# A change to a kernel

A Trainium2 kernel in raw Bass for eight cores. Each change is traced through the code before it is run; then its result is given, and at the end why.

## The inputs

From the reference program:

~~~python
D_MODEL = 1024
BATCH = 8
SEQ = 2048
DEPTH = 4
DEC_BATCH = 128
DEC_SEQ = 4
N_MIXERS = 3
N_A = (DEPTH + 2) // 3
N_B = (DEPTH + 1) // 3
N_C = DEPTH // 3
EPS = 1e-6
CHUNK = 128
D_SGU = D_MODEL
HEADS_A = 8
HD_A = D_SGU // HEADS_A
D_RNN = D_MODEL
HEADS_B = 16
HD_B = D_RNN // HEADS_B
CONV_W = 4
LRU_C = 8.0
D_S5 = D_MODEL
GROUP_C = 16
G_C = D_S5 // GROUP_C
P_C = 64
D_FF = 4 * D_MODEL
def setup_inputs(seed: int = 0) -> dict:
    key = jax.random.key(seed)
    ks = list(jax.random.split(key, 40))
    f32 = jnp.float32
    def nrm(idx, shape, scale):
        return jax.random.normal(ks[idx], shape, f32) * scale
    u_lam = jax.random.uniform(ks[20], (N_B, D_RNN), f32, minval=0.9, maxval=0.999)
    s_lam = u_lam ** (1.0 / LRU_C)
    lam = jnp.log(s_lam) - jnp.log1p(-s_lam)
    lam_im = jnp.broadcast_to(jnp.pi * jnp.arange(P_C, dtype=f32), (N_C, G_C, P_C)) + nrm(25, (N_C, G_C, P_C), 0.01)
    log_dt = jax.random.uniform(ks[26], (N_C, G_C), f32, minval=math.log(1e-3), maxval=math.log(1e-1))
    return {
        'x_prompt': nrm(0, (BATCH, SEQ, D_MODEL), 1.0),
        'x_sample': nrm(1, (DEC_BATCH, DEC_SEQ, D_MODEL), 1.0),
        'state_rglru_conv': nrm(2, (N_B, DEC_BATCH, CONV_W - 1, D_RNN), 1.0),
        'state_rglru_h': nrm(3, (N_B, DEC_BATCH, D_RNN), 0.5),
        'state_s5_re': nrm(4, (N_C, DEC_BATCH, G_C, P_C), 0.5),
        'state_s5_im': nrm(5, (N_C, DEC_BATCH, G_C, P_C), 0.5),
        'norm_mix': 1.0 + nrm(6, (DEPTH, D_MODEL), 0.01),
        'norm_ffn': 1.0 + nrm(7, (DEPTH, D_MODEL), 0.01),
        'norm_f': 1.0 + nrm(8, (D_MODEL,), 0.01),
        'w_ff1': nrm(9, (DEPTH, D_MODEL, D_FF), D_MODEL ** -0.5),
        'w_ff2': nrm(10, (DEPTH, D_FF, D_MODEL), D_FF ** -0.5),
        'w_in_a': nrm(11, (N_A, D_MODEL, 2 * D_SGU), D_MODEL ** -0.5),
        'sgu_g': 1.0 + nrm(12, (N_A, D_SGU), 0.01),
        'w_s': nrm(13, (N_A, HEADS_A, CHUNK, CHUNK), CHUNK ** -0.5),
        'b_s': 1.0 + nrm(14, (N_A, HEADS_A, CHUNK), 0.01),
        'w_out_a': nrm(15, (N_A, D_SGU, D_MODEL), D_SGU ** -0.5),
        'w_in_b': nrm(16, (N_B, D_MODEL, 2 * D_RNN), D_MODEL ** -0.5),
        'conv_w': nrm(17, (N_B, CONV_W, D_RNN), CONV_W ** -0.5),
        'conv_b': nrm(18, (N_B, D_RNN), 0.01),
        'w_a': nrm(19, (N_B, HEADS_B, HD_B, HD_B), HD_B ** -0.5),
        'b_a': nrm(21, (N_B, D_RNN), 0.01),
        'w_x': nrm(22, (N_B, HEADS_B, HD_B, HD_B), HD_B ** -0.5),
        'b_x': nrm(23, (N_B, D_RNN), 0.01),
        'lam': lam,
        'w_out_b': nrm(24, (N_B, D_RNN, D_MODEL), D_RNN ** -0.5),
        'w_in_c': nrm(27, (N_C, D_MODEL, D_S5), D_MODEL ** -0.5),
        'lam_re': -0.5 + nrm(28, (N_C, G_C, P_C), 0.01),
        'lam_im': lam_im,
        'log_dt': log_dt,
        'b_re': nrm(29, (N_C, G_C, P_C, GROUP_C), (2.0 * GROUP_C) ** -0.5),
        'b_im': nrm(30, (N_C, G_C, P_C, GROUP_C), (2.0 * GROUP_C) ** -0.5),
        'c_re': nrm(31, (N_C, G_C, GROUP_C, P_C), (2.0 * P_C) ** -0.5),
        'c_im': nrm(32, (N_C, G_C, GROUP_C, P_C), (2.0 * P_C) ** -0.5),
        'd_skip': nrm(33, (N_C, D_S5), 0.5),
        'w_glu': nrm(34, (N_C, D_S5, 2 * D_MODEL), D_S5 ** -0.5),
    }
~~~

## The kernel

This version passes the check below. Parts that the changes do not touch are left out, as marked.

~~~python
import numpy as np
import concourse.bass as bass
import concourse.mybir as mybir
from concourse.bass_utils import run_bass_kernel_spmd
F32 = mybir.dt.float32
BF16 = mybir.dt.bfloat16
I32 = mybir.dt.int32
AF = mybir.ActivationFunctionType
ALU = mybir.AluOpType
AXX = mybir.AxisListType.X
NCORES = 8
D = 1024
# ... lines 13 to 17 left out
TILES = [(0, 512), (512, 512), (1024, 512), (1536, 512), (2048, 64)]
# ... lines 19 to 29 stand in the diff
for _s in STAGES:
    A0[_s], D0[_s], M0[_s] = _a, _d, _m
    _a, _d, _m = _a + JOBS[KIND[_s]][0], _d + JOBS[KIND[_s]][1], _m + JOBS[KIND[_s]][2]
# ... lines 33 to 38 stand in the diff
    return A0["ffn%d" % l] + (min(9 * t + 10, 45) if q == 0 else 45 + 40 * (q - 1) + 8 * t + 8) + between
# ... lines 40 to 43 left out
    for i, st in enumerate(STEPS):
# ... lines 45 to 59 left out
    before = A0["mix1"] + norms + 4 * k
    half = 2 if k < RG else 1
    return before + half if what == "x" else before + 2 * half
def build():
    nc = bass.Bass("TRN2", target_bir_lowering=False)
    pe, act, dve, pool, sp = nc.tensor, nc.scalar, nc.vector, nc.gpsimd, nc.sync
    def din(name, shape):
        return nc.dram_tensor(name, list(shape), F32, kind="ExternalInput").ap()
    def dout(name, shape):
        return nc.dram_tensor(name, list(shape), F32, kind="ExternalOutput").ap()
    I = {}
    for nm, shp in [("xp", [NP, D]), ("xs", [NS, D]), ("st_conv", [NSEQ * 3, D]), ("st_h", [NSEQ, D]),
                    ("st_re", [NSEQ, 4096]), ("st_im", [NSEQ, 4096]),
                    ("norm_mix", [4, D]), ("norm_ffn", [4, D]), ("norm_f", [D]),
                    ("w_ff1", [4, D, 4 * D]), ("w_ff2", [4, 4 * D, D]),
                    ("w_in_a", [2, D, 2 * D]), ("sgu_g", [2, D]), ("w_s", [2, 8, 128, 128]), ("b_s", [2, 8, 128]),
                    ("w_out_a", [2, D, D]), ("w_in_b", [1, D, 2 * D]), ("conv_w", [1, 4, D]), ("conv_b", [1, D]),
# ... lines 77 to 82 left out
        I[nm] = din(nm, shp)
    O = {}
    for nm, shp in [("y_p", [NP, D]), ("y_s", [NS, D]), ("v_s", [2, NS, D]), ("conv_p", [3, D]), ("h_p", [D]),
                    ("conv_s", [NSEQ * 3, D]), ("h_s", [NSEQ, D]), ("sre_p", [4096]), ("sim_p", [4096]),
                    ("sre_s", [NSEQ, 4096]), ("sim_s", [NSEQ, 4096])]:
        O[nm] = dout(nm, shp)
    x = nc.alloc_sbuf_tensor("x", [128, 8, NT], F32)
    W_at = (nc.sbuf_base + 63) // 64 * 64
# ... lines 91 to 93 left out
    onesb = nc.alloc_sbuf_tensor("onesb", [128, 128], BF16)
    identb = nc.alloc_sbuf_tensor("identb", [128, 128], BF16)
# ... lines 96 to 105 stand in the diff
    rs = [nc.alloc_sbuf_tensor("rs%d" % i, [128, 512], F32) for i in range(2)]
    ps = nc.alloc_psum_tensor("ps", [128, 8, 512], F32)
    region = (nc.sbuf_base + 63) // 64 * 64
    class Layout:
        def __init__(self):
            self.at = region
        def __call__(self, name, shape, dt):
            size = 2 if dt == BF16 else 4
            t = nc.alloc_sbuf_tensor_at(name, list(shape), dt, offset=self.at)
            self.at += (int(np.prod(shape[1:])) * size + 63) // 64 * 64
            assert self.at <= nc.sbuf_usable_end, name
            return t
    sem = nc.alloc_semaphore
# ... lines 119 to 125 stand in the diff
    s_act, s_dve = sem("s_act"), sem("s_dve")
    NCONST = 13
    class Ring:
        def __init__(self, first, full, free, size=4):
            self.first, self.full, self.free, self.size, self.k = first, full, free, size, 0
        def fill(self, n=1):
            if self.k + n > self.size:
                pe.wait_ge(self.free, self.k + n - self.size)
            bank = self.first + self.k % self.size
            self.k += n
            return bank
        def take(self, eng, n=1):
            eng.wait_ge(self.full, self.k + n)
            bank = self.first + self.k % self.size
            self.k += n
            return bank
    class Steps:
# ... lines 143 to 150 left out
        def seq(self, ins):
            self(ins)
            self.wait()
    def small(eng, out, in_, s):
        with nc.allow_non_contiguous_dma(reason="small parameters"):
            eng.dma_start(out=out, in_=in_).then_inc(s, 16)
# ... lines 157 to 166 stand in the diff
    f_rl = [lay("rl%d" % i, [128, 512], F32) for i in range(2)]
    s_h = sem("s_h")
    lay = Layout()
# ... lines 170 to 187 left out
    CHUNKS = [(t, ch, min(TILES[t][1], 128)) for t in range(5) for ch in range(max(1, TILES[t][1] // 128))]
    lay = Layout()
# ... lines 190 to 201 left out
    r_a = lay("ra", [128, 2, 2, 512], F32)
    r_im = lay("im", [128, 2, 512], F32)
    r_xe = lay("xext", [128, 2, 528], F32)
# ... lines 205 to 211 stand in the diff
        half = 2 if k < RG else 1
# ... lines 213 to 253 left out
    lay = Layout()
# ... lines 255 to 293 left out
    def ktw(c, d):
# ... lines 295 to 302 stand in the diff
        if kind == 0:
            wblocks += [I["w_in_a"][j, :, 0:1024], I["w_in_a"][j, :, 1024:2048], I["w_out_a"][j]]
# ... lines 305 to 310 left out
    def block_read(k):
        l, i = divmod(k, 11)
        st = "mix%d" % l
        if i >= 3:
# ... lines 315 to 321 stand in the diff
    def w_ready(k):
        pe.wait_ge(s_w[k % 4], 32 * (k // 4 + 1))
        return W[:, k % 4]
    def pool_weights(first, last):
        for k in range(first, last):
            if k >= 4:
                s, v = block_read(k - 4)
                pool.wait_ge(s, v)
            if k == 25:
                pool.wait_ge(s_sp, 8)
                pool.wait_ge(a_full, s5_a("y", 7))
            src = wblocks[k].rearrange("(kc p) f -> p kc f", p=128)
# ... lines 334 to 341 stand in the diff
        pool.memset(onesf[:], 1.0).then_inc(s_const, 1)
        pool.memset(onesb[:], 1.0).then_inc(s_const, 1)
        pool.wait_ge(s_const, 2)
        pool.affine_select(ident[:], onesf[:], pattern=[[-1, 128]], compare_op=ALU.is_equal, fill=0.0, base=0,
                           channel_multiplier=1).then_inc(s_const, 1)
        pool.affine_select(tril[:], onesf[:], pattern=[[1, 128]], compare_op=ALU.is_ge, fill=0.0, base=0,
                           channel_multiplier=-1).then_inc(s_const, 1)
        pool.affine_select(mask[:], onesf[:, 0:8], pattern=[[-16, 8]], compare_op=ALU.is_ge, fill=0.0, base=0,
                           channel_multiplier=1).then_inc(s_const, 1)
        pool.wait_ge(s_const, 5)
        pool.affine_select(mask[:], mask[:], pattern=[[16, 8]], compare_op=ALU.is_ge, fill=0.0, base=15,
                           channel_multiplier=-1).then_inc(s_const, 1)
# ... lines 354 to 361 stand in the diff
        for wt, nm in [(r_Wa, "w_a"), (r_Wx, "w_x")]:
            srcv = I[nm][0].rearrange("(c h2) i j -> h2 i c j", h2=2)
            for h2 in range(2):
                with nc.allow_non_contiguous_dma(reason="block diagonal"):
                    pool.dma_start(out=wt[64 * h2:64 * h2 + 64, :, 64 * h2:64 * h2 + 64],
                                   in_=srcv[h2]).then_inc(s_rw, 16)
# ... lines 368 to 385 stand in the diff
        sp.sem_inc(s_stage, 1)
    def sp_ffn(st):
        begin(sp, st)
        sp.sem_inc(s_stage, 1)
# ... lines 390 to 392 left out
        sp.dma_start(out=p_raw[:, 0, :], in_=I["lam_re"][0].rearrange("g p -> (g p)").rearrange("(k q) -> k q", q=128)).then_inc(s_pl, 16)
        sp.dma_start(out=p_raw[:, 1, :], in_=I["lam_im"][0].rearrange("g p -> (g p)").rearrange("(k q) -> k q", q=128)).then_inc(s_pl, 16)
        sp.dma_start(out=p_raw[:8, 3, :], in_=I["d_skip"][0].rearrange("(c p) -> c p", p=128)).then_inc(s_pl, 16)
# ... lines 396 to 420 left out
        sp.dma_start(out=r_stin[0][:48, :], in_=I["st_conv"][:, :]).then_inc(s_rst, 16)
        sp.dma_start(out=r_stin[1][:16, :], in_=I["st_h"][:, :]).then_inc(s_rst, 16)
# ... lines 423 to 428 left out
        sp.dma_start(out=O["conv_s"], in_=r_stin[0][:48, :]).then_inc(s_rdma, 16)
        sp.wait_ge(ry_free, rg_out(3, 7) + 4)
        sp.dma_start(out=O["h_s"], in_=r_stin[1][:16, :]).then_inc(s_rdma, 16)
        sp.wait_ge(s_rdma, 96)
        sp.sem_inc(s_stage, 1)
    def sp_s5():
        begin(sp, "mix2")
        sp.dma_start(out=c_sin[:], in_=I["st_re"][:, :]).then_inc(s_x0d, 16)
        sp.wait_ge(a_full, s5_a("x0", 0))
        sp.dma_start(out=c_sin[:], in_=I["st_im"][:, :]).then_inc(s_x0d, 16)
# ... lines 439 to 449 left out
        with nc.allow_non_contiguous_dma(reason="state out"):
            for ri, nm in enumerate(["sre_p", "sim_p"]):
                sp.dma_start(out=O[nm].rearrange("(k q) -> q k", q=128), in_=c_Xp[:, ri]).then_inc(s_sod, 16)
        for ri, nm in enumerate(["sre_s", "sim_s"]):
            sp.wait_ge(d_free, D0["mix2"] + (64 if ri == 0 else 80))
            sp.dma_start(out=O[nm], in_=c_so[:]).then_inc(s_sod, 16)
# ... lines 456 to 474 stand in the diff
        sp_prep(1)
        sp_s5()
        sp_ffn("ffn2")
# ... lines 478 to 490 stand in the diff
    def out_a(b):
        return A0["out"] + min(b // 4 + 2, 5) + b + 1
    def pe_program():
        A, Dr = Ring(0, a_full, a_free), Ring(4, d_full, d_free)
# ... lines 495 to 499 left out
        def turn(bank, col0, in_ap, rows, cols):
            return pe.transpose(ps[:cols, bank, col0:col0 + rows], in_ap, ident[:rows, :rows])
        def norm(m, n):
            pe.wait_ge(s_sq, m + 1)
            bk = A.fill()
            acc(ps[:, bk, :n], [(onesb[:, :], sq[:, c, :n]) for c in range(8)], a_full)
        def out_proj(n, Wo, yb, first=0, last=8):
# ... lines 507 to 523 stand in the diff
            for ri in range(2):
                ins = turn(bk, 128 * ri, p_cdup[:, ri].rearrange("p d q -> p (d q)"), 128, 128)
            ins.then_inc(d_full, 1)
# ... lines 527 to 546 left out
        def ffn(l):
# ... lines 548 to 582 left out
            pe.drain().then_inc(s_stage, 1)
        def sgu(l, j):
# ... lines 585 to 600 stand in the diff
                        a_full)
            def mix(t, ch):
# ... lines 603 to 609 stand in the diff
                pm = ps[:, bk:bk + 2, :].rearrange("p b f -> p (b f)")
# ... lines 611 to 614 left out
                ins.then_inc(d_full, 2)
# ... lines 616 to 621 stand in the diff
            pe.wait_ge(s_gw, 16 * (j + 1))
            for hh in range(2):
                bk = Dr.fill()
# ... lines 625 to 634 stand in the diff
# ... lines 635 to 640 left out
                if t < 3:
                    v(t + 1, 2)
                    v(t + 1, 3)
# ... lines 644 to 649 stand in the diff
        def rg():
            st, wb0 = "mix1", 11
# ... lines 652 to 833 left out
        def out():
# ... lines 835 to 838 left out
            for t in range(5):
# ... lines 840 to 843 left out
                rows = min(w, 128)
                for bi in range(max(1, w // 128)):
                    for R, hh in ((A, 0), (Dr, 1)):
                        bk = R.fill()
# ... lines 848 to 855 stand in the diff
        ffn(1)
# ... lines 857 to 863 left out
    def act_program():
        A = Ring(0, a_full, a_free)
        own = Steps(act, s_act)
# ... lines 867 to 871 left out
        def norm_sq(t0, n):
            act.activation(out=sq[:, :, :n], in_=x[:, :, t0:t0 + n], func=AF.Square).then_inc(s_sq, 1)
        def norm_rt(m, n):
# ... lines 875 to 878 left out
            act.activation(out=rs[m % 2][:, :n], in_=ps[:, bk, :n], func=AF.Ln, scale=1.0 / D,
# ... lines 880 to 893 stand in the diff
# ... lines 894 to 901 left out
        def ffn(l):
# ... lines 903 to 939 left out
            act.drain().then_inc(s_stage, 1)
        def sgu(l, j):
            st = "mix%d" % l
# ... lines 943 to 957 stand in the diff
                                       func=AF.Gelu).then_inc(a_free, 1)
                    act.wait_ge(a_free, A.k)
                    if i >= 4:
                        act.wait_ge(s_vb, 17 * j + i - 3)
                    act.activation(out=g_vb[ch][:cn, :], in_=vgf[i % 2][:cn, :], func=AF.Square,
                                   accum_out=g_ss[:cn, ch, 0:1]).then_inc(s_vsq, 1)
            def u(t):
# ... lines 965 to 968 left out
# ... lines 969 to 993 stand in the diff
                    return [(s, 2 * (k % 4) + s, slice(0, 512)) for s in range(2)]
                return [(0, c, slice(64 * c, 64 * c + 64)) for c in range(8)]
            def xext(k):
# ... lines 997 to 1002 left out
                else:
                    banks[k] = [A.take(act)]
                    xe = r_xe[:].rearrange("p s n -> p (s n)")[:, 0:896].rearrange("p (b j) -> p b j", j=7)
                    act.activation(out=xe[:, :, 3:7], in_=ps[:, banks[k][0], :].rearrange("p (b j) -> p b j", j=4), func=AF.Copy)
            def tap(k):
                if k >= 2:
# ... lines 1009 to 1015 stand in the diff
                for s in range(2 if k < RG else 1):
                    bk = A.take(act)
                    act.activation(out=r_gate[:, k % 2, s, :], in_=ps[:, bk, :], func=AF.Gelu).then_inc(a_free, 1)
            def tanhs(k):
                if k == 0:
                    act.wait_ge(s_pc, 5)
                for dst, col in ((r_a[:, k % 2], 1), (r_im, 2)):
                    if col == 2 and k > 0:
                        act.wait_ge(s_bx, k)
                    for s, c, cols in chunks(k):
# ... lines 1026 to 1032 stand in the diff
                n = 2 if k < RG else 1
                im = r_im[:, 0:n, :]
# ... lines 1035 to 1047 stand in the diff
            norm_rt(M0[st], 512)
# ... lines 1049 to 1131 left out
        def out():
# ... lines 1133 to 1136 left out
            for t in range(5):
# ... lines 1138 to 1141 left out
                rows = min(w, 128)
# ... lines 1143 to 1153 stand in the diff
        ffn(1)
# ... lines 1155 to 1159 left out
    def dve_program():
        Dr = Ring(4, d_full, d_free)
        own = Steps(dve, s_dve)
        seq = own.seq
# ... lines 1164 to 1169 left out
        def resid(t, first=0, last=8):
            t0, w = TILES[t]
            for oc in range(first, last):
                bk = Dr.take(dve)
# ... lines 1174 to 1184 stand in the diff
            own(dve.tensor_tensor(out, a, b, ALU.add))
# ... lines 1186 to 1406 left out
        def sgu(l, j):
# ... lines 1408 to 1410 left out
            vgf = [g_vg[0][:], g_wsn[:].rearrange("p g t -> p (g t)")]
# ... lines 1412 to 1417 stand in the diff
                dve.wait_ge(s_vsq, 17 * j + i + 1)
                dve.tensor_scalar(g_ss[:cn, ch, 1:2], g_ss[:cn, ch, 0:1], 1.0 / D, EPS, ALU.mult, ALU.add).then_inc(s_ms, 1)
            def v(t, ch):
                i, cn = index[t, ch], min(TILES[t][1], 128)
                dve.wait_ge(s_pw, 17 * j + i + 1)
                if t == 4:
                    dve.scalar_tensor_tensor(vgf[1][:cn, :], vgf[0][:cn, :], g_ss[:cn, ch, 2:3], g_sgg[:cn, :], ALU.mult,
                                             ALU.mult).then_inc(s_vf, 1)
                dve.scalar_tensor_tensor(g_vb[ch][:cn, :], vgf[i % 2][:cn, :], g_ss[:cn, ch, 2:3], g_sgg[:cn, :], ALU.mult,
                                         ALU.mult).then_inc(s_vb, 1)
            def y(t, ch):
# ... lines 1429 to 1435 left out
                else:
                    ins = dve.tensor_tensor(g_tmp[:, :, :cn].rearrange("p g (b t) -> p g b t", t=4),
                                            pm.rearrange("p g (b t) -> p g b t", t=4),
# ... lines 1439 to 1455 stand in the diff
                v(0, ch)
            norm_t(1)
            dve.wait_ge(s_gwS, 256 * (j + 1))
# ... lines 1459 to 1464 stand in the diff
                mean(t + 1, 0)
# ... lines 1466 to 1473 left out
                resid(t, 0, 4)
# ... lines 1475 to 1480 stand in the diff
            y(3, 2)
# ... lines 1482 to 1487 left out
        def rg():
# ... lines 1489 to 1495 left out
            TT, STT = dve.tensor_tensor, dve.scalar_tensor_tensor
# ... lines 1497 to 1501 left out
            def sums(t, first, last):
                t0, w = TILES[t]
                for oc in range(first, last):
                    bk = Y.take(dve)
# ... lines 1506 to 1516 stand in the diff
                    if k >= 1:
# ... lines 1518 to 1520 left out
                    dve.wait_ge(a_free, rg_a("x", k))
                    own(dve.tensor_copy(r_halo[:, c:c + 2, :], r_xe[:, :, 512:515]))
                    for j in range(3):
                        for s in range(2):
# ... lines 1525 to 1531 stand in the diff
                    dve.wait_ge(s_xcb, k)
                    own(dve.tensor_copy(xe[:, :, 0:3], r_halo_s[:].rearrange("p c (b j) -> p (c b) j", j=3)))
                    own.wait()
                    dve.wait_ge(a_free, rg_a("x", k))
                    dve.tensor_copy(r_convs_o[:].rearrange("p c (b j) -> p (c b) j", j=3), xe[:, :, 4:7]).then_inc(s_co, 1)
                    for j in range(3):
                        if j > 0:
                            own.wait(own.n - 7)
                        for c in range(8):
# ... lines 1541 to 1547 stand in the diff
                    dve.wait_ge(ri_full, rg_ri("i", k - 1))
                dve.tensor_copy(dst, src).then_inc(s_xcb, 1)
            def gated_input(k):
                n = 2 if k < RG else 1
                xc, im = r_xc[:, k % 2, 0:n, :], r_im[:, 0:n, :]
# ... lines 1553 to 1595 left out
            def states_out(si, rows):
                for hh in range(2):
                    bk = Y.take(dve)
# ... lines 1599 to 1605 stand in the diff
                gated_input(k)
# ... lines 1607 to 1629 left out
        def s5():
            st = "mix2"
            begin(dve, st)
            TT = dve.tensor_tensor
# ... lines 1634 to 1724 left out
        def out():
# ... lines 1726 to 1733 left out
            for t in range(5):
# ... lines 1735 to 1737 left out
                rows = min(w, 128)
# ... lines 1739 to 1749 stand in the diff
        ffn(1)
# ... lines 1751 to 1769 left out
    for nm in ["norm_mix", "norm_ffn", "norm_f", "w_ff1", "w_ff2", "w_in_a", "sgu_g", "w_s", "b_s", "w_out_a",
               "w_in_b", "conv_w", "conv_b", "w_a", "b_a", "w_x", "b_x", "lam", "w_out_b", "w_in_c",
               "lam_re", "lam_im", "log_dt", "b_re", "b_im", "c_re", "c_im", "d_skip", "w_glu"]:
        shared[nm] = f(inputs[nm])
    xp = f(inputs["x_prompt"]); xs = f(inputs["x_sample"])
# ... lines 1775 to 1802 left out
~~~

## The check

Each version is built for the chip and then run in the instruction-level simulator with its race detector on. The run must end, and the outputs must be finite and agree with the reference within bounds. A version can fail by a data race, a semaphore race, a deadlock, NaN or inf, wrong values, a read of memory that it has not written, or a refusal by the build. The simulator fills memory that was never written with NaN and refuses most reads of bytes that still belong to an earlier tile.

## Change 1, to the kernel above

~~~diff
--- before.py
+++ after.py
@@ -19,11 +19,11 @@
 EL = 8
 NB = NP // EL
 NBS = NB + NSEQ
-STAGES = ["load", "mix0", "ffn0", "mix1", "ffn1", "mix2", "ffn2", "mix3", "ffn3", "out"]
-JOBS = {"load": (18, 16, 0), "sgu": (79, 76, 5), "ffn": (165, 160, 5), "prep": (174, 168, 5),
+STAGES = ["mix0", "ffn0", "mix1", "ffn1", "mix2", "ffn2", "mix3", "ffn3", "out"]
+JOBS = {"first": (98, 92, 5), "sgu": (79, 76, 5), "ffn": (165, 160, 5), "prep": (174, 168, 5),
         "rg": (71, 0, 5), "s5": (167, 88, 5),
         "out": (22, 17, 5)}
-KIND = {"load": "load", "mix0": "sgu", "mix1": "rg", "mix2": "s5", "mix3": "sgu", "out": "out",
+KIND = {"mix0": "first", "mix1": "rg", "mix2": "s5", "mix3": "sgu", "out": "out",
         "ffn0": "prep", "ffn1": "prep", "ffn2": "ffn", "ffn3": "ffn"}
 A0, D0, M0 = {}, {}, {}
 _a = _d = _m = 0
@@ -33,6 +33,10 @@
 A_END, D_END = _a, _d
 STAGE_NO = {s: i for i, s in enumerate(STAGES)}
 STEPS = [(3, 4), (5, 6), (8, 9), (10, 11)]
+def sgu_a(j, base, t):
+    return A0["mix%d" % (3 * j)] + base + ([9, 13, 19, 19, 19][t] if j == 0 else 0)
+def load_d(b):
+    return D0["mix0"] + [0, 2, 2, 18][b // 4] + b + 1
 def ff1_job(l, q, t):
     m = 5 * q + t
     between = (m >= 1) + 2 * sum(n2 + 2 <= m for n1, n2 in STEPS) if l < 2 else 0
@@ -96,10 +100,11 @@
     mask = nc.alloc_sbuf_tensor("mask", [128, 8], F32)
     tril = nc.alloc_sbuf_tensor("tril", [128, 128], F32)
     cst = nc.alloc_sbuf_tensor("cst", [128, 8], F32)
-    gmix = nc.alloc_sbuf_tensor("gmix", [128, 4, 8], F32)
-    gffn = nc.alloc_sbuf_tensor("gffn", [128, 4, 8], F32)
-    gfin = nc.alloc_sbuf_tensor("gfin", [128, 8], F32)
-    r_convw = nc.alloc_sbuf_tensor("convw", [128, 8, 4], F32)
+    gains = nc.alloc_sbuf_tensor("gains", [128, 72], F32)
+    gmix = gains[:, 0:32].rearrange("p (l c) -> p l c", l=4)
+    gffn = gains[:, 32:64].rearrange("p (l c) -> p l c", l=4)
+    gfin = gains[:, 64:72]
+    r_convw = nc.alloc_sbuf_tensor("convw", [128, 4, 8], F32)
     r_pc = nc.alloc_sbuf_tensor("pc", [128, 8, 8], F32)
     sq_at = (nc.sbuf_base + 63) // 64 * 64
     sq = nc.alloc_sbuf_tensor("sq", [128, 8, 512], BF16)
@@ -119,7 +124,7 @@
     a_full, a_free = sem("a_full"), sem("a_free")
     d_full, d_free = sem("d_full"), sem("d_free")
     s_const = sem("s_const")
-    s_gain = sem("s_gain")
+    s_par = sem("s_par")
     s_w = [sem("s_w%d" % i) for i in range(4)]
     s_stage = sem("s_stage")
     s_sq, s_rs, s_xn = sem("s_sq"), sem("s_rs"), sem("s_xn")
@@ -157,10 +162,12 @@
     def begin(eng, stage):
         if STAGE_NO[stage] > 0:
             eng.wait_ge(s_stage, 4 * STAGE_NO[stage])
-    lay = Layout()
-    xin = [lay("xin%d" % i, [128, 1024], F32) for i in range(6)]
-    s_xin = [sem("s_xin%d" % i) for i in range(6)]
-    BLOCKS = [(b, 128 if b < 16 else 64) for b in range(17)]
+    xin = [nc.alloc_sbuf_tensor_at("xin%d" % i, [128, 1024], F32, offset=W_at + 3 * 16384 + 4096 * i) for i in range(4)]
+    s_xin = [sem("s_xin%d" % i) for i in range(4)]
+    rows0 = nc.alloc_sbuf_tensor_at("rows0", [72, 128], F32, offset=sq_at)
+    rows1 = nc.alloc_sbuf_tensor_at("rows1", [64, 128], F32, offset=sq_at + 512)
+    def blocks(t):
+        return [(b, 128) for b in range(4 * t, 4 * t + 4)] if t < 4 else [(16, 64)]
     lay = Layout()
     f_xn = lay("xn_all", [128, 8, NT], BF16)
     f_hb = [lay("hb%d" % i, [128, 8, 512], BF16) for i in range(2)]
@@ -205,7 +212,7 @@
     r_xcb = lay("xcb", [128, 2, 512], BF16)
     r_stin = [nc.alloc_sbuf_tensor_at("stin%d" % i, [64, 1024], F32, offset=sq_at + 4096 * i) for i in range(2)]
     ri_full, ri_free, ry_full, ry_free = sem("ri_full"), sem("ri_free"), sem("ry_full"), sem("ry_free")
-    s_rp, s_rst, s_rw, s_rz = sem("s_rp"), sem("s_rst"), sem("s_rw"), sem("s_rz")
+    s_rst, s_rw, s_rz = sem("s_rst"), sem("s_rw"), sem("s_rz")
     s_pc, s_xcb, s_P, s_m, s_bx, s_yb = sem("s_pc"), sem("s_xcb"), sem("s_P"), sem("s_m"), sem("s_bx"), sem("s_yb")
     s_rdma, s_hx, s_co, s_ho = sem("s_rdma"), sem("s_hx"), sem("s_co"), sem("s_ho")
     def rg_ri(what, k):
@@ -295,8 +302,8 @@
         return c_wt[c % 2][:, 4096 + 128 * d:4096 + 128 * (d + 1)]
     lay = Layout()
     o_xf = [lay("xf%d" % i, [128, 8, 512], F32) for i in range(2)]
-    o_yo = [lay("yo%d" % i, [128, 1024], F32) for i in range(2)]
-    s_yo = [sem("s_yo%d" % i) for i in range(2)]
+    o_yo = [lay("yo%d" % i, [128, 1024], F32) for i in range(6)]
+    s_yo = [sem("s_yo%d" % i) for i in range(6)]
     wblocks = []
     for l in range(4):
         kind, j = l % 3, l // 3
@@ -315,7 +322,7 @@
             q, second = divmod(i - 3, 2)
             return (d_full, ff2_job(l, 5 * q + 4)) if second else (a_full, ff1_job(l, q, 4))
         if l % 3 == 0:
-            return [(a_full, A0[st] + 79), (a_full, A0[st] + 71), (d_full, D0[st] + 76)][i]
+            return [(a_full, sgu_a(l // 3, 79, 4)), (a_full, sgu_a(l // 3, 71, 4)), (d_full, D0[st] + (92 if l == 0 else 76))][i]
         if l % 3 == 1:
             return [(a_full, rg_a("gate", RG)), (a_full, rg_a("x", RG)), (ry_full, rg_out(4, 7))][i]
         return [(a_full, s5_a("u", 4)), (d_full, s5_gate(39)), (a_full, s5_a("gate", 39))][i]
@@ -334,8 +341,8 @@
             for hh in range(2):
                 pool.dma_start(out=W[:, k % 4, 4 * hh:4 * hh + 4, :],
                                in_=src[:, 4 * hh:4 * hh + 4, :]).then_inc(s_w[k % 4], 16)
-    def pool_sgu(j):
-        for i, (t, ch, cn) in enumerate(CHUNKS):
+    def pool_sgu(j, first=0, last=17):
+        for i, (t, ch, cn) in list(enumerate(CHUNKS))[first:last]:
             pool.wait_ge(s_ms, 17 * j + i + 1)
             pool.tensor_tensor(g_ss[:cn, ch, 2:3], g_ss[:cn, ch, 1:2], cst[:cn, 3:4], ALU.pow).then_inc(s_pw, 1)
     def pool_program():
@@ -354,8 +361,16 @@
         pool.tensor_copy(identb[:], ident[:]).then_inc(s_const, 1)
         for i, v in enumerate([EPS, 1.0, 0.0, -0.5, 1.0 + 2.0 ** -23, float(np.log(0.5))]):
             pool.memset(cst[:, i:i + 1], v).then_inc(s_const, 1)
-        pool_weights(0, 4)
-        pool_sgu(0)
+        pool_weights(1, 2)
+        pool.wait_ge(s_w[1], 32)
+        pool_weights(0, 1)
+        pool.wait_ge(s_w[0], 32)
+        pool_weights(2, 3)
+        pool_sgu(0, 0, 8)
+        pool.wait_ge(a_full, A0["mix0"] + 54)
+        pool.wait_ge(d_full, load_d(15))
+        pool_weights(3, 4)
+        pool_sgu(0, 8)
         pool_weights(4, 15)
         begin(pool, "mix1")
         pool.wait_ge(s_rz, 1)
@@ -368,18 +383,41 @@
         pool_weights(15, 37)
         pool_sgu(1)
         pool_weights(37, 44)
+    def load_block(b, rows):
+        if b >= 4:
+            sp.wait_ge(d_full, load_d(b - 4))
+        src = I["xp"][b * 128:(b + 1) * 128, :] if b < 16 else I["xs"][:, :]
+        sp.dma_start(out=xin[b % 4][:rows, :], in_=src).then_inc(s_xin[b % 4], 16)
     def sp_sgu(st, j):
         begin(sp, st)
+        if j == 0:
+            for b, rows in blocks(0):
+                load_block(b, rows)
+            for out, src in [(rows0[0:32, :], I["norm_mix"].rearrange("l (c p) -> (l c) p", p=128)),
+                             (rows0[32:64, :], I["norm_ffn"].rearrange("l (c p) -> (l c) p", p=128)),
+                             (rows0[64:72, :], I["norm_f"].rearrange("(c p) -> c p", p=128)),
+                             (rows1[0:32, :], I["conv_w"][0].rearrange("k (c p) -> (k c) p", p=128))]:
+                sp.dma_start(out=out, in_=src).then_inc(s_par, 16)
+            for i, nm in enumerate(["conv_b", "b_a", "b_x", "lam"]):
+                sp.dma_start(out=rows1[32 + 8 * i:40 + 8 * i, :],
+                             in_=I[nm][0].rearrange("(c p) -> c p", p=128)).then_inc(s_par, 16)
         small(sp, g_sgg[:], I["sgu_g"][j].partition_broadcast(128), s_gp)
         small(sp, g_bs[:].rearrange("p g t -> p (g t)"), I["b_s"][j].rearrange("g t -> (g t)").partition_broadcast(128),
               s_gp)
         sp.dma_start(out=g_wsn[:], in_=I["w_s"][j].rearrange("g t s -> t g s")).then_inc(s_gw, 16)
         for g_ in range(8):
             small(sp, g_w4[:, g_, :], I["w_s"][j, g_, 0:4, 0:4].rearrange("t s -> s t"), s_gw4)
+        if j == 0:
+            for b, rows in blocks(1):
+                load_block(b, rows)
         sp.wait_ge(s_gw4, 128 * (j + 1))
         sp.wait_ge(s_gz, j + 1)
         for b_ in range(NSEQ):
             sp.dma_start(out=g_wS32[4 * b_:4 * b_ + 4, :, 4 * b_:4 * b_ + 4], in_=g_w4[:]).then_inc(s_gwS, 16)
+        if j == 0:
+            for t in range(2, 5):
+                for b, rows in blocks(t):
+                    load_block(b, rows)
         sp.wait_ge(s_vf, j + 1)
         sp.dma_start(out=O["v_s"][j], in_=g_vg[1][:64].rearrange("p g t -> p (g t)")).then_inc(s_vout, 16)
         sp.wait_ge(s_vout, 16 * (j + 1))
@@ -456,19 +494,6 @@
             sp.wait_ge(s_sod, 32 + 16 * (ri + 1))
         sp.sem_inc(s_stage, 1)
     def sp_program():
-        small(sp, gmix[:], I["norm_mix"].rearrange("l (c p) -> p l c", p=128), s_gain)
-        small(sp, gffn[:], I["norm_ffn"].rearrange("l (c p) -> p l c", p=128), s_gain)
-        small(sp, gfin[:], I["norm_f"].rearrange("(c p) -> p c", p=128), s_gain)
-        for k in range(4):
-            small(sp, r_convw[:, :, k], I["conv_w"][0, k].rearrange("(c p) -> p c", p=128), s_rp)
-        for idx, nm in enumerate(["conv_b", "b_a", "b_x", "lam"]):
-            small(sp, r_pc[:, :, idx], I[nm][0].rearrange("(c p) -> p c", p=128), s_rp)
-        for b, rows in BLOCKS:
-            if b >= 6:
-                sp.wait_ge(d_full, b - 5)
-            src = I["xp"][b * 128:(b + 1) * 128, :] if b < 16 else I["xs"][:, :]
-            sp.dma_start(out=xin[b % 6][:rows, :], in_=src).then_inc(s_xin[b % 6], 16)
-        sp.sem_inc(s_stage, 1)
         sp_sgu("mix0", 0)
         sp_prep(0)
         sp_rg()
@@ -478,13 +503,13 @@
         sp_sgu("mix3", 1)
         sp_ffn("ffn3")
         begin(sp, "out")
-        for b, rows in BLOCKS:
+        for b, rows in [(b, 128 if b < 16 else 64) for b in range(17)]:
             sp.wait_ge(a_free, out_a(b))
             sp.wait_ge(d_free, D0["out"] + b + 1)
             dst = O["y_p"][b * 128:(b + 1) * 128, :] if b < 16 else O["y_s"][:, :]
-            sp.dma_start(out=dst, in_=o_yo[b % 2][:rows, :]).then_inc(s_yo[b % 2], 16)
-        sp.wait_ge(s_yo[0], 16 * 9)
-        sp.wait_ge(s_yo[1], 16 * 8)
+            sp.dma_start(out=dst, in_=o_yo[b % 6][:rows, :]).then_inc(s_yo[b % 6], 16)
+        for i in range(6):
+            sp.wait_ge(s_yo[i], 16 * (3 if i < 5 else 2))
         sp.wait_ge(s_sod, 64)
         sp.wait_ge(s_rdma, 96)
         sp.wait_ge(s_vout, 32)
@@ -507,17 +532,22 @@
             for oc in range(first, last):
                 bk = Dr.fill()
                 acc(ps[:, bk, :n], [(Wo[:, fc, oc * 128:(oc + 1) * 128], yb[:, fc, :n]) for fc in range(8)], d_full)
-        def load():
-            pe.wait_ge(s_const, NCONST)
-            for b, rows in BLOCKS:
-                pe.wait_ge(s_xin[b % 6], 16 * (b // 6 + 1))
+        def load(t):
+            for b, rows in blocks(t):
+                pe.wait_ge(s_xin[b % 4], 16 * (b // 4 + 1))
                 for hh in range(2):
                     R = A if hh == 0 or b == 16 else Dr
                     bk = R.fill()
                     for j_ in range(4):
                         c = 4 * hh + j_
-                        ins = turn(bk, j_ * 128, xin[b % 6][:rows, c * 128:(c + 1) * 128], rows, 128)
+                        ins = turn(bk, j_ * 128, xin[b % 4][:rows, c * 128:(c + 1) * 128], rows, 128)
                     ins.then_inc(R.full, 1)
+                assert b == 16 or Dr.k == load_d(b)
+        def params():
+            pe.wait_ge(s_par, 128)
+            bk = A.fill()
+            turn(bk, 0, rows0[:], 72, 128)
+            turn(bk, 72, rows1[:], 64, 128).then_inc(a_full, 1)
         def prep_c(c):
             pe.wait_ge(s_pcd, 64 * (c + 1))
             bk = Dr.fill()
@@ -585,16 +615,17 @@
             st, wb0 = "mix%d" % l, 11 * l
             assert A.k == A0[st] and Dr.k == D0[st]
             begin(pe, st)
-            Wu, Wv = w_ready(wb0), w_ready(wb0 + 1)
             index = {(t, ch): i for i, (t, ch, cn) in enumerate(CHUNKS)}
             def v(t, ch):
                 cn, c0 = min(TILES[t][1], 128), ch * 128
+                Wv = w_ready(wb0 + 1)
                 for hf in range(2):
                     bk = A.fill()
                     acc(ps[:cn, bk, :], [(g_xn[t % 2][:, kc, c0:c0 + cn], Wv[:, kc, hf * 512:(hf + 1) * 512])
                                          for kc in range(8)], a_full)
             def u(t):
                 w = TILES[t][1]
+                Wu = w_ready(wb0)
                 for fc in range(8):
                     bk = A.fill()
                     acc(ps[:, bk, :w], [(Wu[:, kc, fc * 128:(fc + 1) * 128], g_xn[t % 2][:, kc, :w]) for kc in range(8)],
@@ -603,7 +634,7 @@
                 cn = min(TILES[t][1], 128)
                 pe.wait_ge(s_vb, 17 * j + index[t, ch] + 1)
                 if t == 0 and ch == 0:
-                    pe.wait_ge(d_free, D0[st] + 2)
+                    pe.wait_ge(d_free, D0[st] + (6 if j == 0 else 2))
                 if t == 4:
                     pe.wait_ge(s_wm, j + 1)
                 bk = Dr.fill(2)
@@ -616,6 +647,10 @@
             def out(t):
                 pe.wait_ge(s_y, 17 * j + min(4 * t + 4, 17))
                 out_proj(TILES[t][1], w_ready(wb0 + 2), g_xn[t % 2])
+            if j == 0:
+                pe.wait_ge(s_const, NCONST)
+                load(0)
+                params()
             norm(M0[st], 512)
             pe.wait_ge(s_xn, M0[st] + 1)
             v(0, 0)
@@ -625,10 +660,15 @@
                 for j_ in range(4):
                     ins = turn(bk, j_ * 128, g_wsn[:, 4 * hh + j_, :], 128, 128)
                 ins.then_inc(d_full, 1)
-            for ch in range(1, 4):
-                v(0, ch)
+            v(0, 1)
+            if j == 0:
+                load(1)
+            v(0, 2)
+            v(0, 3)
             norm(M0[st] + 1, 512)
             u(0)
+            if j == 0:
+                load(2)
             for t in range(4):
                 mix(t, 0)
                 mix(t, 1)
@@ -644,6 +684,9 @@
                     norm(M0[st] + t + 2, TILES[t + 2][1])
                 out(t)
                 u(t + 1)
+                if j == 0 and t == 0:
+                    load(3)
+                    load(4)
             mix(4, 0)
             out(4)
             pe.drain().then_inc(s_stage, 1)
@@ -848,8 +891,6 @@
                         for j_ in range(4):
                             ins = turn(bk, j_ * 128, o_xf[t % 2][:, 4 * hh + j_, bi * 128:bi * 128 + rows], 128, rows)
                         ins.then_inc(R.full, 1)
-        load()
-        pe.drain().then_inc(s_stage, 1)
         sgu(0, 0)
         ffn(0)
         rg()
@@ -880,14 +921,19 @@
                            bias=cst[:, 0:1]).then_inc(a_free, 1)
             act.wait_ge(a_free, A.k)
             act.activation(out=rs[m % 2][:, :n], in_=rs[m % 2][:, :n], func=AF.Exp, scale=-0.5).then_inc(s_rs, 1)
-        def load():
-            act.wait_ge(s_const, NCONST)
-            for b, rows in BLOCKS:
+        def load(t):
+            for b, rows in blocks(t):
                 for hh in (0, 1) if b == 16 else (0,):
                     bk = A.take(act)
                     pv_ = ps[:, bk, :].rearrange("p (j t) -> p j t", j=4)[:, :, :rows]
                     act.activation(out=x[:, 4 * hh:4 * hh + 4, b * 128:b * 128 + rows], in_=pv_,
                                    func=AF.Copy).then_inc(a_free, 1)
+        def params():
+            bk = A.take(act)
+            act.activation(out=gains[:], in_=ps[:, bk, 0:72], func=AF.Copy)
+            act.activation(out=r_convw[:].rearrange("p k c -> p (k c)"), in_=ps[:, bk, 72:104], func=AF.Copy)
+            act.activation(out=r_pc[:, 0:4, :].rearrange("p i c -> p (i c)"), in_=ps[:, bk, 104:136],
+                           func=AF.Copy).then_inc(a_free, 1)
         def prep_blocks(c):
             for ri in range(2):
                 bk = A.take(act)
@@ -943,15 +989,23 @@
             begin(act, st)
             vgf = [g_vg[0][:], g_wsn[:].rearrange("p g t -> p (g t)")]
             index = {(t, ch): i for i, (t, ch, cn) in enumerate(CHUNKS)}
+            def sq_of(t):
+                if j == 0:
+                    act.wait_ge(a_free, A.k)
+                    if t < 4:
+                        act.wait_ge(d_free, load_d(4 * t + 3))
+                norm_sq(*TILES[t])
             def v(t):
                 cn = min(TILES[t][1], 128)
                 table(GELU)
                 for ch in range(max(1, TILES[t][1] // 128)):
                     i = index[t, ch]
+                    if j == 0 and i == 2:
+                        load(1)
                     if i >= 2:
                         act.wait_ge(s_vb, 17 * j + i - 1)
                     elif i == 1:
-                        act.wait_ge(d_full, D0[st] + 2)
+                        act.wait_ge(d_full, D0[st] + (6 if j == 0 else 2))
                     for hf in range(2):
                         bk = A.take(act)
                         act.activation(out=vgf[i % 2][:cn, hf * 512:(hf + 1) * 512], in_=ps[:cn, bk, :],
@@ -969,25 +1023,37 @@
                 for fc in range(8):
                     bk = A.take(act)
                     act.activation(out=g_u[:, fc, :w], in_=ps[:, bk, :w], func=AF.Gelu).then_inc(a_free, 1)
-            norm_sq(*TILES[0])
+            if j == 0:
+                act.wait_ge(s_const, NCONST)
+                load(0)
+                params()
+            sq_of(0)
             norm_rt(M0[st], 512)
-            norm_sq(*TILES[1])
+            if j > 0:
+                sq_of(1)
             for t in range(5):
                 v(t)
+                if j == 0 and t == 0:
+                    sq_of(1)
                 if t < 4:
                     norm_rt(M0[st] + t + 1, TILES[t + 1][1])
-                if t < 3:
-                    norm_sq(*TILES[t + 2])
+                if j > 0 and t < 3:
+                    sq_of(t + 2)
                 u(t)
+                if j == 0 and t < 3:
+                    if t < 2:
+                        load(t + 2)
+                    if t == 1:
+                        load(4)
+                    sq_of(t + 2)
             act.drain().then_inc(s_stage, 1)
         def rg():
             st = "mix1"
             begin(act, st)
             RI = Ring(6, ri_full, ri_free, 2)
-            act.wait_ge(s_rp, 128)
             table(LNEXP)
-            own.seq(act.activation(out=r_pc[:, :, 6], in_=r_pc[:, :, 3], func=AF.Exp, scale=-1.0))
-            act.activation(out=r_pc[:, :, 4], in_=r_pc[:, :, 6], func=AF.Ln, bias=cst[:, 1:2]).then_inc(s_pc, 1)
+            own.seq(act.activation(out=r_pc[:, 6, :], in_=r_pc[:, 3, :], func=AF.Exp, scale=-1.0))
+            act.activation(out=r_pc[:, 4, :], in_=r_pc[:, 6, :], func=AF.Ln, bias=cst[:, 1:2]).then_inc(s_pc, 1)
             banks = {}
             def chunks(k):
                 if k < RG:
@@ -1009,7 +1075,7 @@
                     act.wait_ge(s_yb, k - 1)
                 for s, c, cols in chunks(k):
                     ins = act.activation(out=r_xc[:, k % 2, s, cols], in_=ps[:, banks[k][s], cols], func=AF.Identity,
-                                         scale=r_convw[:, c, 3:4], bias=r_pc[:, c, 0:1])
+                                         scale=r_convw[:, 3, c:c + 1], bias=r_pc[:, 0, c:c + 1])
                     if k < RG or c == 7:
                         ins.then_inc(a_free, 1)
             def gate(k):
@@ -1026,7 +1092,7 @@
                         if k < RG or c == 0:
                             bk = RI.take(act)
                         ins = act.activation(out=dst[:, s, cols], in_=ps[:, bk, cols], func=AF.Tanh, scale=0.5,
-                                             bias=r_pc[:, c, col:col + 1])
+                                             bias=r_pc[:, col, c:c + 1])
                         if k < RG or c == 7:
                             ins.then_inc(ri_free, 1)
             def exps(k):
@@ -1035,13 +1101,13 @@
                 act.wait_ge(s_P, k + 1)
                 act.wait_ge(ri_free, rg_ri("i", k))
                 for s, c, cols in chunks(k):
-                    own(act.activation(out=r_im[:, s, cols], in_=r_a[:, k % 2, s, cols], func=AF.Exp, scale=r_pc[:, c, 4:5],
-                                       bias=r_pc[:, c, 4:5]))
+                    own(act.activation(out=r_im[:, s, cols], in_=r_a[:, k % 2, s, cols], func=AF.Exp, scale=r_pc[:, 4, c:c + 1],
+                                       bias=r_pc[:, 4, c:c + 1]))
                 own.wait()
                 own(act.activation(out=im, in_=im, func=AF.Ln, scale=-1.0, bias=cst[:, 4:5]))
                 for s, c, cols in chunks(k):
                     a = r_a[:, k % 2, s, cols]
-                    ins = act.activation(out=a, in_=a, func=AF.Exp, scale=r_pc[:, c, 5:6], bias=r_pc[:, c, 5:6])
+                    ins = act.activation(out=a, in_=a, func=AF.Exp, scale=r_pc[:, 5, c:c + 1], bias=r_pc[:, 5, c:c + 1])
                 own.wait()
                 act.activation(out=im, in_=im, func=AF.Exp, scale=0.5, bias=cst[:, 5:6]).then_inc(s_m, 1)
             norm_sq(*TILES[0])
@@ -1143,11 +1209,9 @@
                 for bi in range(max(1, w // 128)):
                     b = 4 * t + bi
                     bk = A.take(act)
-                    if b >= 2:
-                        act.wait_ge(s_yo[b % 2], 16 * (b // 2))
-                    act.activation(out=o_yo[b % 2][:rows, 0:512], in_=ps[:rows, bk, :], func=AF.Copy).then_inc(a_free, 1)
-        load()
-        act.drain().then_inc(s_stage, 1)
+                    if b >= 6:
+                        act.wait_ge(s_yo[b % 6], 16 * (b // 6))
+                    act.activation(out=o_yo[b % 6][:rows, 0:512], in_=ps[:rows, bk, :], func=AF.Copy).then_inc(a_free, 1)
         sgu(0, 0)
         ffn(0)
         rg()
@@ -1174,11 +1238,10 @@
                 dve.tensor_tensor(x[:, oc, t0:t0 + w], ps[:, bk, :w], x[:, oc, t0:t0 + w], ALU.add).then_inc(d_free, 1)
         def four(bk):
             return ps[:, bk, :].rearrange("p (j t) -> p j t", j=4)
-        def load():
-            dve.wait_ge(s_const, NCONST)
-            for b, rows in BLOCKS[:16]:
+        def load(t):
+            for b, rows in blocks(t):
                 bk = Dr.take(dve)
-                dve.tensor_copy(x[:, 4:8, b * 128:b * 128 + rows], four(bk)[:, :, :rows]).then_inc(d_free, 1)
+                dve.tensor_copy(x[:, 4:8, b * 128:b * 128 + rows], four(bk)).then_inc(d_free, 1)
         def mul(out, a, b):
             own(dve.tensor_tensor(out, a, b, ALU.mult))
         def add(out, a, b):
@@ -1412,6 +1475,8 @@
             index = {(t, ch): i for i, (t, ch, cn) in enumerate(CHUNKS)}
             def norm_t(t):
                 t0, w = TILES[t]
+                if j == 0 and t < 4:
+                    dve.wait_ge(d_free, load_d(4 * t + 3))
                 norm(M0[st] + t, t0, w, gmix[:, l, :], g_xn[t % 2][:, :, :w])
             def mean(t, ch):
                 i, cn = index[t, ch], min(TILES[t][1], 128)
@@ -1439,17 +1504,21 @@
                                             g_bs[:, :, 0:4].unsqueeze(2).to_broadcast([128, 8, NSEQ, 4]), ALU.add)
                 ins.then_inc(d_free, 2)
                 if ch == 0:
-                    dve.wait_ge(a_free, A0[st] + (18 + 17 * t if t < 4 else 79))
+                    dve.wait_ge(a_free, sgu_a(j, 18 + 17 * t if t < 4 else 79, t))
                 dve.wait_ge(d_free, Dr.k)
                 dve.tensor_tensor(g_xn[t % 2][:, :, c0:c0 + cn], g_tmp[:, :, :cn], g_u[:, :, c0:c0 + cn],
                                   ALU.mult).then_inc(s_y, 1)
             if j == 0:
-                dve.wait_ge(s_gain, 48)
+                dve.wait_ge(s_const, NCONST)
+                load(0)
+                dve.wait_ge(a_free, A0[st] + 5)
             norm_t(0)
             for hh in range(2):
                 bk = Dr.take(dve)
                 dve.tensor_tensor(g_WmT[:, 4 * hh:4 * hh + 4, :], four(bk),
                                   tril[:, :].unsqueeze(1).to_broadcast([128, 4, 128]), ALU.mult).then_inc(d_free, 1)
+            if j == 0:
+                load(1)
             dve.wait_ge(s_gp, 32 * (j + 1))
             for ch in range(4):
                 mean(0, ch)
@@ -1459,6 +1528,8 @@
             dve.tensor_tensor(g_WmS[:], g_wS32[:], tril[:64, :64].unsqueeze(1).to_broadcast([64, 8, 64]),
                               ALU.mult).then_inc(s_wm, 1)
             dve.wait_ge(s_wm, j + 1)
+            if j == 0:
+                load(2)
             for t in range(3):
                 y(t, 0)
                 y(t, 1)
@@ -1475,6 +1546,8 @@
                 v(t + 1, 3)
                 resid(t, 4, 8)
                 norm_t(t + 2)
+                if j == 0 and t == 0:
+                    load(3)
             y(3, 0)
             y(3, 1)
             mean(4, 0)
@@ -1506,11 +1579,11 @@
                     TT(x[:, oc, t0:t0 + w], ps[:, bk, :w], x[:, oc, t0:t0 + w], ALU.add).then_inc(ry_free, 1)
             def params():
                 dve.wait_ge(s_pc, 1)
-                dve.tensor_scalar(r_pc[:, :, 5], r_pc[:, :, 4], -4.0, None, ALU.mult).then_inc(s_pc, 1)
+                dve.tensor_scalar(r_pc[:, 5, :], r_pc[:, 4, :], -4.0, None, ALU.mult).then_inc(s_pc, 1)
                 dve.wait_ge(s_pc, 2)
-                dve.tensor_scalar(r_pc[:, :, 4], r_pc[:, :, 4], -8.0, None, ALU.mult).then_inc(s_pc, 1)
-                dve.tensor_scalar(r_pc[:, :, 1], r_pc[:, :, 1], 0.5, None, ALU.mult).then_inc(s_pc, 1)
-                dve.tensor_scalar(r_pc[:, :, 2], r_pc[:, :, 2], 0.5, None, ALU.mult).then_inc(s_pc, 1)
+                dve.tensor_scalar(r_pc[:, 4, :], r_pc[:, 4, :], -8.0, None, ALU.mult).then_inc(s_pc, 1)
+                dve.tensor_scalar(r_pc[:, 1, :], r_pc[:, 1, :], 0.5, None, ALU.mult).then_inc(s_pc, 1)
+                dve.tensor_scalar(r_pc[:, 2, :], r_pc[:, 2, :], 0.5, None, ALU.mult).then_inc(s_pc, 1)
             def conv(k):
                 if k < RG:
                     c = 2 * (k % 4)
@@ -1525,7 +1598,7 @@
                             if j + s > 0:
                                 own.wait(own.n - 1)
                             xc = r_xc[:, k % 2, s, :]
-                            own(STT(xc, r_xe[:, s, j:j + 512], r_convw[:, c + s, j:j + 1], xc, ALU.mult, ALU.add))
+                            own(STT(xc, r_xe[:, s, j:j + 512], r_convw[:, j, c + s:c + s + 1], xc, ALU.mult, ALU.add))
                     src, dst = r_xc[:, k % 2], r_xcb[:]
                 else:
                     xe = r_xe[:].rearrange("p s n -> p (s n)")[:, 0:896].rearrange("p (b j) -> p b j", j=7)
@@ -1541,7 +1614,7 @@
                             if j > 0 and c > 0:
                                 own.wait(own.n - 7)
                             xc = r_xc[:, k % 2, 0, 64 * c:64 * c + 64].rearrange("p (b j) -> p b j", j=4)
-                            own(STT(xc, xe[:, 16 * c:16 * c + 16, j:j + 4], r_convw[:, c, j:j + 1], xc, ALU.mult, ALU.add))
+                            own(STT(xc, xe[:, 16 * c:16 * c + 16, j:j + 4], r_convw[:, j, c:c + 1], xc, ALU.mult, ALU.add))
                     src, dst = r_xc[:, k % 2, 0, :], r_xcb[:, 0, :]
                 own.wait()
                 if k >= 1:
@@ -1599,7 +1672,6 @@
                     dve.tensor_copy(r_stin[si][:rows, 512 * hh:512 * hh + 512], ps[:rows, bk, :]).then_inc(ry_free, 1)
             norm_t(0)
             params()
-            dve.wait_ge(s_rp, 128)
             conv(0)
             for k in range(RG):
                 t, q = divmod(k, 4)
@@ -1739,11 +1811,9 @@
                 for bi in range(max(1, w // 128)):
                     b = 4 * t + bi
                     bk = Dr.take(dve)
-                    if b >= 2:
-                        dve.wait_ge(s_yo[b % 2], 16 * (b // 2))
-                    dve.tensor_copy(o_yo[b % 2][:rows, 512:1024], ps[:rows, bk, :]).then_inc(d_free, 1)
-        load()
-        dve.drain().then_inc(s_stage, 1)
+                    if b >= 6:
+                        dve.wait_ge(s_yo[b % 6], 16 * (b // 6))
+                    dve.tensor_copy(o_yo[b % 6][:rows, 512:1024], ps[:rows, bk, :]).then_inc(d_free, 1)
         sgu(0, 0)
         ffn(0)
         rg()
~~~

### Trace

1. Hunks in order.
- Tables: stage "load" goes, kind "first" is (98, 92, 5); new `sgu_a` and `load_d`.
- Small tensors: `gains` holds gmix, gffn, gfin; `r_convw` becomes [128,4,8]; `s_par` replaces `s_gain` and `s_rp`.
- `xin` becomes 4 buffers inside W slot 3; `rows0` and `rows1` lie in `sq`.
- `o_yo` and `s_yo` grow from 2 to 6.
- `block_read` uses the new counts.
- Pool: weights go in order 1, 0, 2, and 3 late; `pool_sgu` is split at 8.
- SP: loads and parameter rows move into `sp_sgu`.
- PE, ACT, DVE: `load(t)` and `params` sit inside `sgu(0,0)`; the load drains go.
- rg: `r_pc` and `r_convw` indices are swapped.

2. A jobs on PE for j=0, running totals: load(0) 4, params 5, norm 6, v(0,0) 8, v(0,1) 10, load(1) 14, v(0,2..3) 18, norm 19, u(0) 27, load(2) 31. Then v(1) 39, norm 40, u(1) 48, load(3) 52, load(4) 54 (block 16 puts both halves on A). Then v(2) 62, norm 63, u(2) 71, v(3) 79, norm 80, u(3) 88, v(4) 90, u(4) 98. JOBS says 98. `sgu_a(j, 18+17*t, t)` gives 18+9=27, 35+13=48, 52+19=71, 69+19=88, and 79+19=98, all ends of u(t). `block_read` gets 98 for Wu and 71+19=90 for Wv, the last v. The counts agree.

3. D jobs: load(0) 1-4, w_s transposes 5-6, load(1) 7-10, load(2) 11-14, mix(0) 15-22, out(0) 23-30, load(3) 31-34. `load_d` gives 1, 2+4+1=7, 2+8+1=11, 18+12+1=31. The assert `Dr.k == load_d(b)` holds. The total is 76+16=92. `D0+6` in PE mix and ACT v covers the two w_s transposes.

4. Does ACT take A banks in PE's order? ACT: load(0), params, norm_rt, v with i=0 and 1, `if j == 0 and i == 2: load(1)`, i=2 and 3, norm_rt, u(0), load(2), v(1), norm_rt, u(1), load(3), load(4), v(2), and so on. This is PE's sequence. DVE: load(0), two WmT, load(1), load(2), y(0,*), resid(0), load(3), y(1,*). It matches the D sequence.

5. Can the start deadlock? PE load(1) needs a_free 7 to 10, which ACT gives with i=0 and i=1; i=1 waits d_full 6, issued just before v(0,1). Its D jobs 7-10 need d_free 3-6, from load(0) and WmT. DVE waits in load(1) before `mean(0, ch)`, but nothing that PE does up to load(1) needs a mean. ACT needs s_vb 1 only at i=2, after its load(1). SP's blocks 4-7 wait d_full 1 to 4. DVE then waits s_gwS; SP issues those before block 8. Who increments s_gz is in lines left out; the printed SP code puts no load(2) in front of it. No cycle is found.

6. Later loads. Before v(1), ACT `sq_of(2)` waits d_free 14, met by DVE load(2), which precedes y(0,0). PE load(3) needs d_free 30, which resid(0) completes. DVE reaches load(3) after norm_t(2), which needs ACT norm_rt(2), and that precedes u(1). ACT `sq_of(3)` waits 34 after load(4); DVE load(3) comes before y(1,0). For block 16 SP waits d_full `load_d(12)`=31. No cycle.

7. Can Pool hold up DVE? `pool_sgu(0,0,8)` serves tiles 0 and 1. Then Pool waits a_full 54 and d_full 34. DVE first needs s_pw 9 in v(2,0), at t=1. PE issues load(4) at the end of t=0, and load(3) and load(4) need only ACT u(1), DVE resid(0) and SP. Pool is released before s_pw 9 is needed.

8. Slot 3 is read by transposes from `xin`, then overwritten by weight 3. Four buffers of 4096 bytes fill exactly 16384. a_full 54 covers every A transpose and d_full 34 every D one. Refilling `xin[b % 4]` waits only `load_d(b-4)`, the second half's increment; the first half's transposes were issued earlier on PE, and the Trainium skill on TensorE states that MATMULs start and complete in program order. `s_xin[0]` serves blocks 0, 4, 8, 12, 16, and each refill waits for a read that waited the previous 16. No increments mix.

9. `rows0` and `rows1`: 72x128 and 64x128 fp32, 512 bytes per partition each, inside the 8192 of `sq`. There are 4+4 DMAs, so `s_par` reaches 128, and PE waits for 128. Every row is written: 0-31, 32-63, 64-71; and 0-31, then 8 rows at 32, 40, 48, 56. The output is columns 0-71 and 72-135 of one bank. Does the first Square overwrite `rows0` early? ACT takes that bank only after the second transpose, and `sq_of(0)` waits a_free 5. Closed.

10. Parameter layout: column l*8+c matches `gmix[:, l, :]`; 64-71 is gfin; 72-103 is (k c), 104-135 is (i c), as the swapped rg indices read them. All printed rg uses were swapped. Only the last of three ACT copies increments a_free; ScalarE's queue is strict FIFO per the Trainium skill on PSUM, and its attached increment fires on completion. DVE waits `A0[st] + 5` before gains; that also covers its later reads of r_convw and r_pc. ACT's own rg reads follow its wait on a_free 5. Whether a left-out line still names `s_gain` or `s_rp` cannot be seen.

11. x: ACT writes chunks 0-3, DVE 4-7. ACT's Square waits its own a_free and d_free `load_d(4t+3)`. DVE's norm_t waits its own d_free, and s_rs orders ACT's half before it. Tile 4 is wholly ACT's. The residual writes come after s_rs, so after the Square read.
`sq` reuse: `sq_of(t+2)` follows norm_rt(t+1), whose take proves that PE read the old `sq`. Closed.

12. Stage barriers: one increment disappears on each of four engines, and stage numbers fall by one, so `4 * STAGE_NO` still balances; mix0 waits for nothing. The g buffers no longer overlie `xin`, so early g writes meet no older reader.

13. Output: blocks 0, 6, 12 give 3 per semaphore, index 4 has 4, 10, 16, and index 5 has 5, 11, matching `3 if i < 5 else 2`. From b=6 the writers wait `16 * (b // 6)`. The layout needs 2x16384+6x4096=57344 bytes. The printed fixed tensors come to about 148200 (x 67584, W 65536, sq 8192, rs 4096, small ones under 3 KiB), leaving about 64800 of 208 KiB. It fits with over 5 KiB spare.

14. For j=1 all offsets are 0, and `sq_of` stays ahead of `u` as before.

15. No fault follows from the printed lines. The riskiest new access is weight 3 landing on `xin`; `pool.wait_ge(a_full, A0["mix0"] + 54)` with `pool.wait_ge(d_full, load_d(15))` closes it. What remains is left-out lines that might hold a stale name or count. The forecast is a pass.

Verdict before the run: it passes the check (chance of passing: 82 in 100).

### Result

The version passed the check. It also gave the right result on a Trainium2 chip.

## Why change 1 passed

A near version deadlocked:

~~~text
DeadlockException: Deadlock detected!
simulate(): machine quiescent with 5 timeline(s) still parked — deadlock:
  Core 0: SP waits for PE, PE waits for DVE, DVE waits for SP.
  Core 0: SP is stuck at I-413 (EventSemaphore, just before kernel.py:390): d_full (Sem102) is 14 and must be >= 31. PE I-1068 (Matmult, kernel.py:641) would add 2, but comes 8 instructions after I-1060, where PE is stuck; 856 more instructions would add to it.
[cut]
~~~

From that version to this one:

~~~diff
--- before.py
+++ after.py
@@ -406,14 +406,17 @@
               s_gp)
         sp.dma_start(out=g_wsn[:], in_=I["w_s"][j].rearrange("g t s -> t g s")).then_inc(s_gw, 16)
-        if j == 0:
-            for t in range(1, 5):
-                for b, rows in blocks(t):
-                    load_block(b, rows)
         for g_ in range(8):
             small(sp, g_w4[:, g_, :], I["w_s"][j, g_, 0:4, 0:4].rearrange("t s -> s t"), s_gw4)
+        if j == 0:
+            for b, rows in blocks(1):
+                load_block(b, rows)
         sp.wait_ge(s_gw4, 128 * (j + 1))
         sp.wait_ge(s_gz, j + 1)
         for b_ in range(NSEQ):
             sp.dma_start(out=g_wS32[4 * b_:4 * b_ + 4, :, 4 * b_:4 * b_ + 4], in_=g_w4[:]).then_inc(s_gwS, 16)
+        if j == 0:
+            for t in range(2, 5):
+                for b, rows in blocks(t):
+                    load_block(b, rows)
         sp.wait_ge(s_vf, j + 1)
         sp.dma_start(out=O["v_s"][j], in_=g_vg[1][:64].rearrange("p g t -> p (g t)")).then_inc(s_vout, 16)
~~~

The code decides this case: SP must issue the `s_gwS` copies before any load that waits for `mix`. Block 16 waits `load_d(12)`, which is 18+12+1 = 31, a count that PE reaches only in `load(3)`, after `mix(0, ...)` and `out(0)`. DVE waits `dve.wait_ge(s_gwS, 256 * (j + 1))` before its `load(2)`, and `load(2)` frees D jobs 11 to 14.

The near version queued blocks 4 to 16 ahead of the `g_wS32` copies. Its message shows SP parked at `d_full` 14, needing 31. 14 is the end of PE's `load(2)`. PE's next D job is `mix(0, 0)`, whose `Dr.fill(2)` needs `d_free` 12, while DVE has freed only 10. That this is the wait at I-1060 is likely, since the message names no semaphore there. DVE waits for SP, which closes the circle.

Here, of the loads that wait, only `blocks(1)` stands ahead, waiting `d_full` 1 to 4, all from `load(0)`. The 16 copies then bring `s_gwS` to 256, DVE passes, and only after them come `for t in range(2, 5)` and the wait for 31. The earlier waits on `s_gw4` and `s_gz` depend on no later load in the printed lines.

The trace in hindsight. The forecast was right. Step 5 decided it: it found blocks 4 to 7 waiting `d_full` 1 to 4 and the `s_gwS` copies issued before block 8. Step 6 gave the other half, with block 16 waiting 31, though it did not join the two into the circle that the near version met. No step misleads, but step 7's "need only" is too narrow: the A fills of PE's `load(4)` also wait for `a_free` 49 and 50, which ACT's `load(3)` gives right after u(1), so its conclusion stands. The pass settles step 5's doubt about the unseen `s_gz` increment and step 10's about a left-over `s_gain` or `s_rp`; both rested on left-out lines.

To carry over. When loads with ring waits are moved into a stage's in-order DMA queue, compare the count that each load waits for with what the transfers queued behind it must first release on the consumer engines.
